# A change to a kernel

A Trainium2 kernel in Tile. Each change is traced through the code before it is run; then its result is given, and at the end why.

## The inputs

From the reference program:

~~~python
D_MODEL = 1024
BATCH = 1
SEQ = 128
DEPTH = 2
DEC_BATCH = 1
DEC_SEQ = 512
PAST_LEN = 256
GRID_W = 64
N_MIXERS = 2
N_HYENA_LAYERS = (DEPTH + 1) // 2
N_ATTN_LAYERS = DEPTH // 2
N_HEADS = 8
N_KV_HEADS = 2
HEAD_DIM = 128
QKV_DIM = (N_HEADS + 2 * N_KV_HEADS) * HEAD_DIM
Q_BLOCK = 128
ROPE_THETA = 10000.0
QK_EPS = 1e-6
HYENA_ORDER = 2
POS_EMB_DIM = 33
FILTER_WIDTH = 64
N_INNER_MLPS = 2
FAST_DECAY_PCT = 0.3
SLOW_DECAY_PCT = 1.5
DECAY_TARGET = 1e-2
MOD_SHIFT = 0.0
D_FF = 2816
LN_EPS = 1e-5
N_MOD = 6
DN_ALPHA = (2 * DEPTH) ** 0.25
DN_BETA = (8 * DEPTH) ** -0.25
kernel_name = 'hybrid_hyena_gqa_diffusion_step'
F32 = jnp.float32
~~~

The reference program's inputs, by name, type and shape:

~~~text
x_prompt: float32 [1, 128, 1024]
x_sample: float32 [1, 512, 1024]
cache_k: float32 [1, 1, 256, 2, 128]
cache_v: float32 [1, 1, 256, 2, 128]
c: float32 [1, 1024]
c_ctx: float32 [1024]
w_mod: float32 [2, 1024, 6144]
b_mod: float32 [2, 6144]
ln_g: float32 [2, 2, 1024]
ln_b: float32 [2, 2, 1024]
hy_in_w: float32 [1, 1024, 3072]
hy_in_b: float32 [1, 3072]
hy_short_w: float32 [1, 3, 3072]
hy_short_b: float32 [1, 3072]
hy_pos_w1: float32 [1, 33, 64]
hy_pos_b1: float32 [1, 64]
hy_pos_w2: float32 [1, 2, 64, 64]
hy_pos_b2: float32 [1, 2, 64]
hy_pos_wout: float32 [1, 64, 2048]
hy_freq: float32 [1, 64]
hy_filt_bias: float32 [1, 1024]
hy_out_w: float32 [1, 1024, 1024]
hy_out_b: float32 [1, 1024]
at_qkv_w: float32 [1, 1024, 1536]
at_qkv_b: float32 [1, 1536]
at_q_gain: float32 [1, 128]
at_k_gain: float32 [1, 128]
at_o_w: float32 [1, 1024, 1024]
at_o_b: float32 [1, 1024]
ff_in_w: float32 [2, 1024, 5632]
ff_in_b: float32 [2, 5632]
ff_conv_w: float32 [2, 3, 5632]
ff_conv_b: float32 [2, 5632]
ff_out_w: float32 [2, 2816, 1024]
ff_out_b: float32 [2, 1024]
~~~

## The kernel

This version passes the check below. Parts that the changes do not touch are left out, as marked.

~~~python
import math
from contextlib import ExitStack
import numpy as np
import concourse.bacc as bacc
import concourse.bass as bass
import concourse.tile as tile
from concourse import bass_utils, mybir
from concourse.masks import make_identity
F32 = mybir.dt.float32
F32R = mybir.dt.float32r
AF = mybir.ActivationFunctionType
ALU = mybir.AluOpType
AX = mybir.AxisListType
P = 128
D = 1024
KD = D // P
L = 512
LC = 128
NT = L + LC
FF = 2816
KF = FF // P
WC = 644
WO = 642
C0 = 514
ALPHA = 4.0 ** 0.25
# ... lines 26 to 33 left out
LAT3 = (0, 1, 2)
REST = (3, 4)
ALL5 = (0, 1, 2, 3, 4)
def shape_constants():
    f4 = np.float32
    def pos(n):
# ... lines 40 to 44 left out
        lo, hi = math.log(1e-2) / 1.5, math.log(1e-2) / 0.3
# ... lines 46 to 71 left out
    cols = np.tile(np.arange(64), L // 64).astype(f4)
# ... lines 73 to 77 left out
    rope = np.stack([cos2, sin2]).reshape(2, 4, P, P).transpose(2, 0, 1, 3).astype(f4)
# ... lines 79 to 81 left out
def laid_out(x):
    def col(a):
        return a.reshape(-1, P).T
    def dup(a):
        return np.concatenate([a, a]).reshape(P, 1)
    parts = [("c", col(x["c"])), ("cc", col(x["c_ctx"])), ("bm0", col(x["b_mod"][0])), ("bm1", col(x["b_mod"][1])),
# ... lines 88 to 95 stand in the diff
    for k, a in parts:
        COLS[k] = (n, n + a.shape[1])
        n += a.shape[1]
    out = {"cols": np.concatenate([a for _, a in parts], 1)}
    fm = np.zeros((P, 4, P), np.float32)
    w1, w2 = x["hy_pos_w1"][0], x["hy_pos_w2"][0]
    for r in range(2):
        fm[64 * r:64 * r + 33, 0, 64 * r:64 * r + 64] = w1
        fm[64 * r:64 * r + 64, 1, 64 * r:64 * r + 64] = w2[0]
        fm[64 * r:64 * r + 64, 2 + r, :] = np.concatenate([w2[1], w2[1]], 1)
# ... lines 106 to 111 stand in the diff
    out["xr"] = xt
    out["w_mod"] = x["w_mod"]
    out["hy_in"] = x["hy_in_w"][0].reshape(KD, P, 12, 256).transpose(2, 1, 0, 3)
    out["ff_in"] = x["ff_in_w"].reshape(2, KD, P, KF, 256).transpose(0, 3, 2, 1, 4)
    out["hy_out"] = x["hy_out_w"][0].reshape(KD, P, D).transpose(1, 0, 2)
    out["at_o"] = x["at_o_w"][0].reshape(KD, P, D).transpose(1, 0, 2)
    out["ff_out"] = x["ff_out_w"].reshape(2, KF, P, 2, 512).transpose(0, 3, 2, 1, 4)
    out["qkv"] = x["at_qkv_w"][0].reshape(KD, P, 3, 512).transpose(2, 1, 0, 3)
    out["qkv_b"] = x["at_qkv_b"]
    g = [x["at_k_gain"][0], x["at_q_gain"][0]]
    out["gains"] = np.concatenate([np.stack([a, a.reshape(64, 2)[:, ::-1].reshape(P)]) for a in g]).reshape(1, 4 * P)
    out["ck"] = x["cache_k"][0, 0].transpose(2, 1, 0)
    out["cv"] = x["cache_v"][0, 0].reshape(2, P, 256).transpose(1, 0, 2)
# ... lines 125 to 130 stand in the diff
        self.n = 0
        self.cst = self.pool(ctx, "cst")
        self.wp = self.pool(ctx, "wp")
        self.sp = self.pool(ctx, "sp")
        self.open_psum()
        self.dram = ctx.enter_context(tc.tile_pool(name="dram", bufs=1, space=bass.MemoryType.DRAM))
    def uid(self, s):
        self.n += 1
        return f"{s}_{self.n}"
    def pool(self, stack, name, side=None, bufs=1, space=None):
        kw = {"space": space} if space else {}
        return stack.enter_context(self.tc.tile_pool(name=name, bufs=bufs, side=side, reuse_waits="tile", **kw))
    def open_psum(self):
        self.psum_stack = ExitStack()
        self.p1 = self.pool(self.psum_stack, "p1", bufs=8, space=bass.MemoryType.PSUM)
    def ps1(self):
        return self.p1.tile([P, 512], F32, tag="p1", name=self.uid("p1"))
    def raw(self, shape):
        return self.wp.tile(shape, F32, tag="raw", name=self.uid("raw"), bufs=3)
# ... lines 150 to 156 stand in the diff
        self.nc.scalar.copy(out=hi, in_=full)
        (lo_eng or self.nc.vector).tensor_tensor(out=lo, in0=full, in1=hi.bitcast(F32), op=ALU.subtract)
    def mm3(self, out, sh, sl, mh, ml, start, stop):
        mm = self.nc.tensor.matmul
        mm(out, lhsT=sh, rhs=mh, start=start, stop=False)
        mm(out, lhsT=sh, rhs=ml, start=False, stop=False)
        mm(out, lhsT=sl, rhs=mh, start=False, stop=stop)
    def vec(self, name):
        a, b = COLS[name]
        return self.cols[:, a:b]
    def setup(self):
        nc, io, cst = self.nc, self.io, self.cst
        self.cols = cst.tile([P, io["cols"].shape[1]], F32, name="cols")
# ... lines 170 to 189 left out
    def ln_g(self, l, j):
        return self.vec("ln_g")[:, (2 * l + j) * 8:(2 * l + j + 1) * 8]
    def ln_b(self, l, j):
        return self.vec("ln_b")[:, (2 * l + j) * 8:(2 * l + j + 1) * 8]
# ... lines 194 to 197 left out
    def mods_units(self, l, rounds):
        nc = self.nc
        for r in rounds:
            ps = None
            for k in range(KD):
                if ps is None:
                    ps = self.ps1()
                raw = self.raw([P, 2048])
                nc.sync.dma_start(out=raw, in_=self.io["w_mod"][l, k * P:(k + 1) * P, r * 2048:(r + 1) * 2048])
                for j in range(4):
                    nc.tensor.matmul(ps[32 * j:32 * j + 32, :], lhsT=self.condT[:, k, :],
                                     rhs=raw[:, j * 512:(j + 1) * 512], start=(k == 0), stop=(k == KD - 1),
                                     skip_group_check=True, tile_position=(0, 32 * j))
                if k == KD - 1:
                    sb = self.small([P, 512])
                    nc.scalar.copy(out=sb, in_=ps)
                    pt = self.ps1()
                    for q in range(4):
                        nc.tensor.transpose(out=pt[:, q * P:(q + 1) * P], in_=sb[:, q * P:(q + 1) * P], identity=self.ident)
                    v = pt.rearrange("p (q j i) -> p i j q", q=4, i=32)
                    for i in range(2):
                        nc.vector.tensor_tensor(
                            out=self.modsT[l][:, i, r * 16:(r + 1) * 16].rearrange("p (j q) -> p j q", q=4),
                            in0=v[:, i], in1=self.vec(f"bm{l}")[:, r * 16:(r + 1) * 16].rearrange("p (j q) -> p j q", q=4),
                            op=ALU.add)
                yield
    def to_dram_rows(self, vecs, n, name):
        nc = self.nc
        ps = self.ps1()
# ... lines 227 to 232 left out
    def derive(self, l):
        nc = self.nc
        v = self.cst.tile([P, 9, 8], F32, tag="derv", name=f"derv{l}", bufs=1)
        tmp = self.cst.tile([P, 8], F32, tag="dtmp", name=f"dtmp{l}", bufs=1)
        for i in range(2):
            nc.vector.tensor_copy(out=v[:, i, :], in_=self.mod(l, i, 2))
            nc.vector.tensor_copy(out=v[:, 2 + i, :], in_=self.mod(l, i, 5))
        nc.vector.tensor_scalar_mul(v[:, 4, :], self.ln_g(l, 0), ALPHA)
        for i in range(2):
            nc.vector.tensor_tensor(out=tmp, in0=self.mod(l, i, 5), in1=self.out_b(l, 1), op=ALU.mult)
            nc.vector.scalar_tensor_tensor(out=v[:, 5 + i, :], in0=self.ln_b(l, 0), scalar=ALPHA, in1=tmp,
                                           op0=ALU.mult, op1=ALU.add)
            if l == 0:
                nc.vector.tensor_tensor(out=v[:, 7 + i, :], in0=self.mod(0, i, 2), in1=self.out_b(0, 0), op=ALU.mult)
        n = 9 if l == 0 else 7
        self.dv = getattr(self, "dv", {})
        self.dv[l] = self.to_dram_rows(v[:, 0:n, :], n, f"dv{l}")
    def derive_next(self):
# ... lines 251 to 254 left out
        for i in range(2):
            nc.vector.tensor_tensor(out=tmp, in0=self.mod(1, i, 2), in1=self.out_b(1, 0), op=ALU.mult)
            nc.vector.scalar_tensor_tensor(out=v[:, 1 + i, :], in0=self.ln_b(0, 1), scalar=ALPHA, in1=tmp,
                                           op0=ALU.mult, op1=ALU.add)
        self.dn = self.to_dram_rows(v, 3, "dn")
    def h_scalars(self, g, b, l, shift, scale, name):
        nc = self.nc
        a = self.cst.tile([P, 2, 8], F32, name=name + "a")
        s = self.cst.tile([P, 2, 8], F32, name=name + "b")
        for i in range(2):
            nc.vector.tensor_tensor(out=a[:, i], in0=self.mod(l, i, scale), in1=g, op=ALU.mult)
# ... lines 266 to 277 stand in the diff
            return h[0], h[1], slice(i * P, (i + 1) * P)
        return h[2], h[3], slice((i - 3) * P, (i - 2) * P)
    def make_h(self, x, i, h, a, b):
        nc = self.nc
        hh, hl, cs = self.h_part(h, i)
        c = 1 if i == 4 else 0
        for q in range(2):
            ps = self.ps1()
            full = self.small([P, 4, P])
            for kk in range(4):
# ... lines 288 to 292 left out
                else:
                    nc.vector.tensor_scalar(out=full[:, kk, :], in0=src, scalar1=a[:, c, k:k + 1], scalar2=b[:, c, k:k + 1],
                                            op0=ALU.mult, op1=ALU.add)
            self.split(full, hh[:, 4 * q:4 * q + 4, cs], hl[:, 4 * q:4 * q + 4, cs])
    def rstd(self, var, out, n, eps_col):
# ... lines 298 to 300 left out
        nc.vector.tensor_scalar_add(ve, var, 1e-5 if eps_col == 0 else 1e-6)
        nc.scalar.activation(sd, ve, AF.Sqrt)
        nc.vector.reciprocal(out=out, in_=sd)
        nc.vector.tensor_tensor(out=sd, in0=out, in1=out, op=ALU.mult)
# ... lines 305 to 316 stand in the diff
        for n in range(2):
            nc.vector.bn_stats(out=st[:, n, :], in_=x[:, n * 512:(n + 1) * 512])
        mv = self.tiny([P, 2], "mv")
        nc.vector.bn_aggr(out=mv, in_=st)
# ... lines 321 to 325 left out
    def fm_load(self, w):
        raw = self.raw([P, KD, 256])
        self.nc.sync.dma_start(out=raw, in_=w)
        return raw
    def fm_weights(self, raw, half):
        wh = self.whl([P, KD, P])
        wl = self.whl([P, KD, P])
        self.split(raw[:, :, half * P:(half + 1) * P], wh, wl, self.nc.gpsimd)
        return wh, wl
    def fm_chunk(self, ws, hh, hl, n):
        ps = self.ps1()
        for k in range(KD):
            self.mm3(ps[:, :n], ws[0][:, k], ws[1][:, k], hh[:, k], hl[:, k], k == 0, k == KD - 1)
        return ps
    def fm_tile(self, raw, half, h):
        ws = self.fm_weights(raw, half)
# ... lines 342 to 354 stand in the diff
        bias = vec[:, o:o + 1]
        for dst, src in ((zs[:, 1:385], ps[0][:, 0:384]), (zs[:, 385:513], ps[1][:, 0:128]), (zs[:, 515:643], ps[1][:, 128:256])):
# ... lines 357 to 432 stand in the diff
        a = self.small([P, n])
        for i, w in enumerate(parts):
            ps = self.ps1()
            nc.tensor.matmul(ps[:, 0:320], lhsT=w, rhs=rhs, start=True, stop=True)
            nc.vector.tensor_scalar(out=a[:, 320 * i:320 * i + 320], in0=ps[:, 0:320], scalar1=b, scalar2=freq,
                                    op0=ALU.add, op1=ALU.mult)
        t = self.small([P, n])
        nc.vector.tensor_scalar(out=t, in0=a, scalar1=1.0 / TWO_PI, scalar2=MAGIC, op0=ALU.mult, op1=ALU.add)
# ... lines 441 to 447 left out
    def filter_mlp(self, fp):
        nc, io = self.nc, self.io
# ... lines 450 to 463 left out
    def filter_consts(self, fp):
        nc, io = self.nc, self.io
# ... lines 466 to 473 left out
    def filter_weights(self, fp, g):
        nc, io = self.nc, self.io
        raw = fp.tile([P, 2, 256], F32, tag="wor", name=f"wor{g}", bufs=2)
# ... lines 477 to 488 left out
    def filter_group(self, fp, g, kst, ws):
        nc = self.nc
        sh, sl, dec, fb = ws
        th, tl, tctx = [], [], None
        for t in (4, 0, 1, 2, 3):
# ... lines 494 to 497 left out
            kt = fp.tile([P, 2, 256], F32, tag="kt", name=f"kt{g}_{t}", bufs=3)
# ... lines 499 to 513 left out
        kst[g] = d
        def piece(j):
            return fp.tile([P, 512], F32, tag="K", name=f"K{g}_{j}", bufs=3)
        for part in range(2):
# ... lines 518 to 533 left out
        for part in range(2):
# ... lines 535 to 538 left out
    def first_h(self, h):
        nc = self.nc
        a, b = self.modsT[0][:, :, 8:16], self.modsT[0][:, :, 0:8]
        for k0 in range(0, KD, 3):
            m = min(3, KD - k0)
            raw = self.raw([P, m, NT])
            nc.sync.dma_start(out=raw, in_=self.io["xt"][:, k0:k0 + m])
            for j in range(m):
                k = k0 + j
                full = self.small([P, NT])
                for i, cs in ((0, slice(0, L)), (1, slice(L, NT))):
                    nc.vector.tensor_scalar(out=full[:, cs], in0=raw[:, j, cs], scalar1=a[:, i, k:k + 1],
# ... lines 551 to 557 stand in the diff
            ch = hy.tile([P, 2, 2, 256], F32R, name=f"dft{nm}h")
            cl = hy.tile([P, 2, 2, 256], F32R, name=f"dft{nm}l")
            for m in range(2):
                t = self.small([P, 2, 256])
                nc.sync.dma_start(out=t, in_=io[key][:, m])
                self.split(t, ch[:, m], cl[:, m])
            cons[nm] = (ch, cl)
        cd = hy.tile([P, 4, P], F32, name="cdft")
        nc.sync.dma_start(out=cd, in_=io["k_cdft"])
# ... lines 567 to 573 left out
        def conv(part, g, half, ps=None):
            if ps is None:
                ps = self.fm_tile(*tile_of(part, g, half), h)
            next(fill, None)
            return self.conv_tile(ps, self.vec("hv"), part * 8 + 2 * g + half, 24)
        class Group:
            pass
        def begin(g):
            q = Group()
            q.eo, q.uc = {}, {}
            q.K = hy.tile([P, 5, 512], F32, tag="K", name=f"Kr{g}")
# ... lines 585 to 591 stand in the diff
            nc.vector.tensor_tensor(out=uc, in0=t1[:, C0:WO], in1=tv[:, C0:WO], op=ALU.mult)
            eo = hy.tile([P, 2, 256], F32, tag="eo", name=self.uid("eo"), bufs=2)
            nc.vector.tensor_tensor(out=eo[:, 0], in0=u[:, 0], in1=u[:, 1], op=ALU.add)
            nc.vector.tensor_tensor(out=eo[:, 1], in0=u[:, 0], in1=u[:, 1], op=ALU.subtract)
            q.eo[half], q.uc[half] = eo, uc
        def turn(q, half):
            if half == 0:
                q.ptc = self.ps1()
                q.pt = [self.ps1(), self.ps1()]
# ... lines 601 to 614 left out
        def spectrum(g, q):
            eh, el, ec = q.e
            K = q.K
            zh = hy.tile([P, 4, 2, 256], F32R, tag="zh", name=self.uid("zh"))
            zl = hy.tile([P, 4, 2, 256], F32R, tag="zl", name=self.uid("zl"))
            def dft(out, m, b0):
                for f in range(2):
                    fs = slice(f * P, (f + 1) * P)
                    for t in range(2):
# ... lines 624 to 631 stand in the diff
                self.split(m1, zh[:, o].rearrange("p f c -> p (f c)"), zl[:, o].rearrange("p f c -> p (f c)"))
            pa = [self.ps1(), self.ps1()]
            dft(pa[0], 0, 0)
            dft(pa[1], 1, 2)
            product(0, 0, pa[0], 2, pa[1], ALU.add)
            product(3, 0, pa[1], 2, pa[0], ALU.subtract)
            pb = [self.ps1(), self.ps1()]
            dft(pb[0], 0, 2)
            dft(pb[1], 1, 0)
            product(2, 1, pb[0], 3, pb[1], ALU.add)
            product(1, 1, pb[1], 3, pb[0], ALU.subtract)
            pc = self.ps1()
# ... lines 644 to 651 stand in the diff
            nc.vector.tensor_tensor(out=m1[:, 1], in0=pc[:, 0:256], in1=ki, op=ALU.mult)
            nc.vector.tensor_tensor(out=m2[:, 1], in0=pc[:, 256:512], in1=kr, op=ALU.mult)
            nc.vector.tensor_tensor(out=yc[:, 0], in0=m1[:, 0], in1=m2[:, 0], op=ALU.add)
            nc.vector.tensor_tensor(out=yc[:, 1], in0=m1[:, 1], in1=m2[:, 1], op=ALU.subtract)
            return zh, zl, yc
        def inverse(g, z, x0s):
            zh, zl, yc = z
            for half in range(2):
                ct = 2 * g + half
                cs = slice(half * P, (half + 1) * P)
                ps, pc = self.ps1(), self.ps1()
                for dst, z0 in ((0, 0), (1, 2)):
                    out = ps[:, dst * 256:(dst + 1) * 256]
                    for m in range(2):
                        for f in range(2):
                            self.mm3(out, zh[:, z0 + m, f, cs], zl[:, z0 + m, f, cs], ih[:, m, f], il[:, m, f],
# ... lines 668 to 676 stand in the diff
                nc.vector.tensor_tensor(out=xy[:, ct, 0:512:2], in0=ye[:, 0], in1=x0[:, 0:512:2], op=ALU.mult)
                nc.vector.tensor_tensor(out=xy[:, ct, 511:0:-2], in0=ye[:, 1], in1=x0[:, 511:0:-2], op=ALU.mult)
                nc.vector.tensor_tensor(out=xy[:, ct, 512:640], in0=pc[:, 0:LC], in1=x0[:, C0:WO], op=ALU.mult)
# ... lines 680 to 685 stand in the diff
                first = [None] * 3
            t1 = conv(1, g, 0, first[0])
            tv = conv(2, g, 0, first[1])
            gated(q, 0, t1, tv)
# ... lines 690 to 692 left out
            turn(q, 0)
            tv = conv(2, g, 1)
            gated(q, 1, t1, tv)
# ... lines 696 to 709 stand in the diff
            got = self.fm_tiles(parts[:3], h, pending) if j == 0 else []
            for half in range(2):
                o = j + half
# ... lines 713 to 722 stand in the diff
    def attention(self, h, hstack, ap, oT, outs, pending, after):
        nc, io, tc = self.nc, self.io, self.tc
        kTh = ap.tile([P, 2, 768], F32R, name="kTh")
# ... lines 726 to 731 left out
        st = ExitStack()
        rp = self.pool(st, "rope")
        qb = rp.tile([P, 1536], F32, name="qkvb")
# ... lines 735 to 741 stand in the diff
            nc.sync.dma_start(out=g.rearrange("p a d -> p (a d)"), in_=io["gains"].broadcast_to([P, 4 * P]))
            for t, nm in enumerate(("k", "q")):
                ta = rp.tile([P, 4, P], F32, name=f"{nm}ta")
                tb = rp.tile([P, 4, P], F32, name=f"{nm}tb")
                nc.gpsimd.tensor_tensor(out=ta, in0=cs, in1=g[:, 2 * t:2 * t + 1].broadcast_to([P, 4, P]), op=ALU.mult)
                nc.gpsimd.tensor_tensor(out=tb, in0=sn, in1=g[:, 2 * t + 1:2 * t + 2].broadcast_to([P, 4, P]), op=ALU.mult)
                gains.append(g[:, 2 * t:2 * t + 1])
                tabs.append((ta, tb))
        def caches():
            cv = self.small([P, 2, 256])
# ... lines 752 to 756 left out
        def act(k, toks):
            r = {}
            for i in toks:
                hh, hl, c = self.h_part(h, i)
                r[i] = (hh[:, k, c], hl[:, k, c])
            return r
        zb = {}
        def biased(c0):
            def done(i, ps):
                z = self.small([P, 4, P])
                nc.vector.tensor_tensor(out=z.rearrange("p h d -> p (h d)"), in0=ps[0], in1=qb[:, c0:c0 + 512], op=ALU.add)
# ... lines 768 to 774 stand in the diff
            nc.vector.tensor_scalar_mul(ss[:, 0:nh], ss[:, 0:nh], 1.0 / P)
            rs = self.tiny([P, nh, 1], f"rs{nh}")
            self.rstd(ss[:, 0:nh], rs.rearrange("p h o -> p (h o)"), nh, 1)
            nc.vector.tensor_tensor(out=z, in0=z, in1=rs.broadcast_to([P, nh, P]), op=ALU.mult)
            if i == 4:
                nc.vector.tensor_tensor(out=z, in0=z, in1=gains[isk].broadcast_to([P, nh, P]), op=ALU.mult)
                return
            ta, tb = tabs[isk]
            nc.gpsimd.tensor_tensor(out=sq.rearrange("p h (d t) -> p h d t", t=2),
# ... lines 784 to 793 left out
        def kv_norm(i):
# ... lines 795 to 804 left out
        def kv_turn(i):
# ... lines 806 to 810 left out
        def q_norm(n, i):
            normed(zb[n * 512, i], 4, i, 1)
        def q_turn(n, i):
            v = turn_heads(zb.pop((n * 512, i)), 4)
            nc.scalar.copy(out=qT[:, 4 * n:4 * n + 4, i * P:(i + 1) * P], in_=v)
        def plan(*items):
            d = {}
            for k, f, *a in items:
                d.setdefault(k, []).append(lambda f=f, a=a: f(*a))
# ... lines 820 to 834 stand in the diff
            pp = self.pool(st2, "pp", side="right", bufs=2)
            sp2 = self.pool(st2, "sp2", bufs=2, space=bass.MemoryType.PSUM)
            self.p1 = self.pool(st2, "spt", bufs=4, space=bass.MemoryType.PSUM)
            def context_scores(grp):
                ps = self.ps1().rearrange("p (h t) -> p h t", h=4)
                pr = pp.tile([P, 4, P], F32, tag="pc", name=self.uid("pc"), bufs=1)
# ... lines 841 to 850 left out
            def context_turn(grp):
                ptc = pp.tile([P, 512], F32, tag="ptc", name=self.uid("ptc"), bufs=1)
                nc.scalar.copy(out=ptc.rearrange("p (h t) -> p h t", h=4), in_=turn_heads(zb["c", grp], 4))
                zb["t", grp] = ptc
            def context_values(grp):
                po = self.ps1()
                nc.tensor.matmul(po, lhsT=vc[:, grp * P:(grp + 1) * P], rhs=zb["t", grp], start=True, stop=True)
                nc.scalar.copy(out=oT[:, 4 * grp:4 * grp + 4, 512:640], in_=po.rearrange("p (h t) -> p h t", h=4))
            heads = {}
# ... lines 860 to 866 stand in the diff
                s = sp2.tile([P, 2, 512], F32, tag="s", name=self.uid("s"))
                for j in range(2):
                    ks = slice(j * 384, (j + 1) * 384)
                    self.mm3(s[:, j, 0:384], qh[:, qs], ql[:, qs], kTh[:, hd // 4, ks], kTl[:, hd // 4, ks], True, True)
                pr = pp.tile([P, 2, 384], F32, tag="pr", name=self.uid("pr"), bufs=3)
# ... lines 872 to 878 left out
            def turned(u, pr, ph, pl):
                for b in range(2):
# ... lines 881 to 884 left out
                    cs = slice((u % 2) * P, (u % 2 + 1) * P)
                    self.split(v, ph[:, 3 * b:3 * b + 3, cs], pl[:, 3 * b:3 * b + 3, cs])
            def values(u, ph, pl):
                hd, qh = u // 4, (u % 4) // 2
# ... lines 889 to 897 left out
            late = None
            for u in range(32):
# ... lines 900 to 907 left out
                if late:
                    values(*late)
                    late = None
                if u % 2 == 1:
                    late = (u, ph, pl)
            values(*late)
        self.open_psum()
    def run(self, outs):
        nc, tc, io = self.nc, self.tc, self.io
        self.setup()
        hstack, xyst, hyst = (ExitStack() for _ in range(3))
        h = self.open_h(hstack)
        kst = {}
        with ExitStack() as st:
# ... lines 922 to 927 left out
            ws = self.filter_weights(fp, 0)
            for _ in m0:
                pass
            for g in range(4):
                nxt = self.filter_weights(fp, g + 1) if g < 3 else None
                self.filter_group(fp, g, kst, ws)
                ws = nxt
                if g == 1:
                    self.first_h(h)
# ... lines 937 to 954 stand in the diff
        with ExitStack() as st:
            gp = self.pool(st, "gbp", side="right")
            gb = [gp.tile([P, D], F32, name=f"gb{i}") for i in range(2)]
            for i in range(2):
# ... lines 959 to 986 stand in the diff
                self.derive_next()
            act = self.act_split(lambda k: hid[:, k], {0: 0, 1: P, 2: 2 * P, 3: 3 * P, 4: C0})
# ... lines 989 to 995 stand in the diff
                y2 = env["bc"].tile([P, D], F32, name="lnb")
                nc.sync.dma_start(out=y2, in_=io["ln_b"].broadcast_to([P, D]))
                def final(i, x):
# ... lines 999 to 1005 stand in the diff
            if l == 1:
                break
            ast = ExitStack()
# ... lines 1009 to 1019 stand in the diff
_OUTS = [(LC, D), (L, D), (LC, 256), (LC, 256)]
def kernel(**inputs):
    nc = bacc.Bacc("TRN2", target_bir_lowering=False, num_devices=1)
# ... lines 1023 to 1025 left out
    io = {n[3:]: nc.dram_tensor(n, a.shape, mybir.dt.from_np(a.dtype), kind="ExternalInput").ap() for n, a in arrays.items()}
    outs = [nc.dram_tensor(f"out_{i}", s, F32, kind="ExternalOutput").ap() for i, s in enumerate(_OUTS)]
    with tile.TileContext(nc) as tc, ExitStack() as ctx:
# ... lines 1029 to 1033 left out
~~~

## The check

Each version is built for the chip and then run in the instruction-level simulator with its race detector on. The run must end, and the outputs must be finite and agree with the reference within bounds. A version can fail by a data race, a semaphore race, a deadlock, NaN or inf, wrong values, a read of memory that it has not written, or a refusal by the build. The simulator fills memory that was never written with NaN and refuses most reads of bytes that still belong to an earlier tile. Tile gives a tile its slot at its first write; tiles of one tag take their slots in the order in which the code first writes them, while other ready work may be reordered; a deadlock over slots is found when the kernel is built.

## Change 1, to the kernel above

~~~diff
--- before.py
+++ after.py
@@ -88,8 +88,6 @@
              ("hv", np.concatenate([col(x["hy_in_b"]), col(x["hy_short_w"]), col(x["hy_short_b"])], 1)),
              ("ln_g", col(x["ln_g"])), ("ln_b", col(x["ln_b"])),
              ("hob", col(x["hy_out_b"])), ("aob", col(x["at_o_b"])), ("fob", col(x["ff_out_b"]))]
-    for l in range(2):
-        parts.append((f"fv{l}", np.concatenate([col(x["ff_in_b"][l]), col(x["ff_conv_w"][l]), col(x["ff_conv_b"][l])], 1)))
     parts += [("fb0", dup(x["hy_pos_b1"][0])), ("fb1", dup(x["hy_pos_b2"][0, 0])), ("fb2", dup(x["hy_pos_b2"][0, 1])),
               ("freq", dup(x["hy_freq"][0]))]
     n = 0
@@ -106,6 +104,8 @@
     out["fmat"] = fm
     wo = x["hy_pos_wout"][0].reshape(64, 2, 4, 256).transpose(0, 2, 1, 3)
     out["wout"] = np.concatenate([wo, wo], 0)
+    out["fv"] = np.stack([np.concatenate([col(x["ff_in_b"][l]), col(x["ff_conv_w"][l]), col(x["ff_conv_b"][l])], 1)
+                          for l in range(2)])
     out["filt_bias"] = x["hy_filt_bias"]
     xt = np.concatenate([x["x_sample"][0], x["x_prompt"][0]], 0)
     out["xt"] = xt.T.reshape(KD, P, NT).transpose(1, 0, 2)
@@ -125,6 +125,46 @@
     out["ln_g"] = x["ln_g"][1, 1].reshape(1, D)
     out["ln_b"] = x["ln_b"][1, 1].reshape(1, D)
     return out
+class TokenPass:
+    def __init__(self, b, act, kt, w, nn, toks, lo_eng):
+        self.b, self.act, self.kt, self.w, self.nn, self.toks, self.lo_eng = b, act, kt, w, nn, toks, lo_eng
+        self.rk, self.wk = 4 // nn, 2 // nn
+        self.parts, self.ws = {}, {}
+        self.raw = None
+        self.next = 0
+    def prep(self, k):
+        b = self.b
+        while self.next <= min(k, self.kt - 1):
+            n = self.next
+            if n % self.rk == 0:
+                m = min(self.rk, self.kt - n)
+                self.raw = b.raw([P, m, self.nn * 512])
+                b.nc.sync.dma_start(out=self.raw, in_=self.w[:, n:n + m, :])
+            if n % self.wk == 0:
+                m = min(self.wk, self.kt - n)
+                self.cur = b.whl([P, m, self.nn * 512]), b.whl([P, m, self.nn * 512])
+                b.split(self.raw[:, n % self.rk:n % self.rk + m, :], *self.cur, self.lo_eng)
+            self.ws[n] = self.cur
+            self.parts[n] = self.act(n, self.toks)
+            self.next += 1
+    def run(self, done, hooks, follow=None, ahead=1):
+        b, kt, nn = self.b, self.kt, self.nn
+        outs = {(i, n): b.ps1() for i in self.toks for n in range(nn)}
+        for k in range(kt):
+            self.prep(k)
+            for f in hooks.get(k, ()):
+                f()
+            self.prep(k + ahead)
+            if follow and k + ahead >= kt:
+                follow.prep(k + ahead - kt)
+            parts, (wh, wl) = self.parts.pop(k), self.ws.pop(k)
+            for i in self.toks:
+                ah, al = parts[i]
+                for n in range(nn):
+                    cs = slice(n * 512, (n + 1) * 512)
+                    b.mm3(outs[i, n], ah, al, wh[:, k % self.wk, cs], wl[:, k % self.wk, cs], k == 0, k == kt - 1)
+        for i in self.toks:
+            done(i, [outs[i, n] for n in range(nn)])
 class Build:
     def __init__(self, ctx, tc, io):
         self.ctx, self.tc, self.nc, self.io = ctx, tc, tc.nc, io
@@ -150,7 +190,9 @@
     def whl(self, shape):
         return self.wp.tile(shape, F32R, tag="whl", name=self.uid("whl"), bufs=6)
     def small(self, shape, dt=F32):
-        return self.sp.tile(shape, dt, tag="small", name=self.uid("small"), bufs=7)
+        return self.sp.tile(shape, dt, tag="small", name=self.uid("small"), bufs=5)
+    def act_tile(self, shape, dt=F32R):
+        return self.sp.tile(shape, dt, tag="act", name=self.uid("act"), bufs=4)
     def tiny(self, shape, tag):
         return self.cst.tile(shape, F32, tag=tag, name=self.uid(tag), bufs=2)
     def split(self, full, hi, lo, lo_eng=None):
@@ -266,12 +308,15 @@
             nc.vector.tensor_tensor(out=s[:, i], in0=self.mod(l, i, scale), in1=b, op=ALU.mult)
             nc.vector.tensor_tensor(out=s[:, i], in0=s[:, i], in1=self.mod(l, i, shift), op=ALU.add)
         return a, s
-    def bcast(self, pool, dram_row):
-        t = pool.tile([P, D], F32, tag="bc", name=self.uid("bc"), bufs=3)
+    def bcast(self, pool, dram_row, bufs=3):
+        t = pool.tile([P, D], F32, tag="bc", name=self.uid("bc"), bufs=bufs)
         self.nc.sync.dma_start(out=t, in_=dram_row.broadcast_to([P, D]))
         return t
-    def open_h(self, stack):
+    def open_h(self, stack, ffn=None):
         hp = self.pool(stack, self.uid("hp"), side="right")
+        if ffn is not None:
+            self.fv = hp.tile([P, 220], F32, name=f"fv{ffn}")
+            self.nc.sync.dma_start(out=self.fv, in_=self.io["fv"][ffn])
         return tuple(hp.tile([P, KD, n], F32R, name=self.uid(s)) for s, n in (("hhA", 384), ("hlA", 384), ("hhB", 256), ("hlB", 256)))
     def h_part(self, h, i):
         if i < 3:
@@ -305,12 +350,12 @@
         nc.vector.tensor_tensor(out=sd, in0=sd, in1=ve, op=ALU.mult)
         nc.vector.tensor_scalar(out=sd, in0=sd, scalar1=-0.5, scalar2=1.5, op0=ALU.mult, op1=ALU.add)
         nc.vector.tensor_tensor(out=out, in0=out, in1=sd, op=ALU.mult)
-    def residual(self, ps, x, g, n):
+    def residual(self, ps, x, g, n, eng):
         nc = self.nc
         t = self.small([P, 512])
         cs = slice(n * 512, (n + 1) * 512)
         nc.vector.tensor_tensor(out=t, in0=ps, in1=g[:, cs], op=ALU.mult)
-        nc.gpsimd.tensor_tensor(out=x[:, cs], in0=x[:, cs], in1=t, op=ALU.add)
+        eng.tensor_tensor(out=x[:, cs], in0=x[:, cs], in1=t, op=ALU.add)
     def layer_norm(self, x):
         nc = self.nc
         st = self.tiny([P, 2, 6], "bnst")
@@ -342,13 +387,13 @@
         return self.fm_chunk(ws, h[0], h[1], 384), self.fm_chunk(ws, h[2], h[3], 256)
     def fm_tiles(self, parts, h, pending):
         ws, a = [], []
-        for p in parts:
+        for j, p in enumerate(parts):
             ws.append(self.fm_weights(*p))
             a.append(self.fm_chunk(ws[-1], h[0], h[1], 384))
-            if pending:
+            if j and pending:
                 pending.pop(0)()
         return [(x, self.fm_chunk(w, h[2], h[3], 256)) for x, w in zip(a, ws)]
-    def conv_tile(self, ps, vec, o, stride):
+    def conv_tile(self, ps, vec, o, stride, odd=False):
         nc = self.nc
         zs = self.zs[self.nz % 3]
         self.nz += 1
@@ -357,76 +402,57 @@
             nc.scalar.activation(dst, src, AF.Identity, bias=bias)
         w = [vec[:, stride * (1 + t) + o:stride * (1 + t) + o + 1] for t in range(3)]
         cb = vec[:, 4 * stride + o:4 * stride + o + 1]
-        t = self.small([P, WO])
+        t = self.act_tile([P, WO], F32) if odd else self.small([P, WO])
         nc.gpsimd.tensor_scalar(out=t, in0=zs[:, 1:1 + WO], scalar1=w[1], scalar2=cb, op0=ALU.mult, op1=ALU.add)
         nc.vector.scalar_tensor_tensor(out=t, in0=zs[:, 0:WO], scalar=w[0], in1=t, op0=ALU.mult, op1=ALU.add)
         nc.vector.scalar_tensor_tensor(out=t, in0=zs[:, 2:2 + WO], scalar=w[2], in1=t, op0=ALU.mult, op1=ALU.add)
         return t
-    def tm_pass(self, act, kt, w, nn, toks, done, lo_eng, hooks={}):
-        nc = self.nc
-        outs = {(i, n): self.ps1() for i in toks for n in range(nn)}
-        cols = nn * 512
-        rk, wk = 4 // nn, 2 // nn
-        raw = wh = wl = None
-        for k in range(kt):
-            for f in hooks.get(k, ()):
-                f()
-            if k % rk == 0:
-                m = min(rk, kt - k)
-                raw = self.raw([P, m, cols])
-                nc.sync.dma_start(out=raw, in_=w[:, k:k + m, :])
-            if k % wk == 0:
-                m = min(wk, kt - k)
-                wh = self.whl([P, m, cols])
-                wl = self.whl([P, m, cols])
-                self.split(raw[:, k % rk:k % rk + m, :], wh, wl, lo_eng)
-            parts = act(k, toks)
-            for i in toks:
-                ah, al = parts[i]
-                for n in range(nn):
-                    cs = slice(n * 512, (n + 1) * 512)
-                    self.mm3(outs[i, n], ah, al, wh[:, k % wk, cs], wl[:, k % wk, cs], k == 0, k == kt - 1)
-        for i in toks:
-            done(i, [outs[i, n] for n in range(nn)])
+    def tm_pass(self, act, kt, w, nn, toks, lo_eng):
+        return TokenPass(self, act, kt, w, nn, toks, lo_eng)
     def act_split(self, full, offs, eng=None):
         def act(k, toks):
             lo = offs[toks[0]]
             hi = offs[toks[-1]] + P
             src = full(k)[:, lo:hi]
-            th = self.small([P, hi - lo], F32R)
-            tl = self.small([P, hi - lo], F32R)
+            th = self.act_tile([P, hi - lo])
+            tl = self.act_tile([P, hi - lo])
             self.split(src, th, tl, eng if toks == LAT3 else None)
             return {i: (th[:, offs[i] - lo:offs[i] - lo + P], tl[:, offs[i] - lo:offs[i] - lo + P]) for i in toks}
         return act
-    def out_projection(self, act, kt, w, xs, gates, finish, hooks=None):
+    def out_passes(self, act, kt, w):
         v, g = self.nc.vector, self.nc.gpsimd
-        def half0(i, ps):
-            self.residual(ps[0], xs[i], gates()[1 if i == 4 else 0], 0)
-        def done(i, ps):
+        if kt == KD:
+            return [self.tm_pass(act, kt, w, 2, LAT3, v), self.tm_pass(act, kt, w, 2, REST, v)]
+        return [self.tm_pass(act, kt, w[0], 1, ALL5, v), self.tm_pass(act, kt, w[1], 1, LAT3, v),
+                self.tm_pass(act, kt, w[1], 1, REST, g)]
+    def out_projection(self, passes, xs, gates, finish, hooks=None):
+        def done(i, ps, n0=None):
             for n, p in enumerate(ps):
-                self.residual(p, xs[i], gates()[1 if i == 4 else 0], n + 2 - len(ps))
-        if kt == KD:
-            wl, nn, at, e1 = w, 2, (0, 2, 4, 6), g
+                self.residual(p, xs[i], gates()[1 if i == 4 else 0], n if n0 is None else n0,
+                              self.nc.vector if i in REST else self.nc.gpsimd)
+        if len(passes) == 2:
+            last, at = done, (0, 2, 4, 6)
         else:
-            wl, nn, at, e1 = w[1], 1, (0, 5, 10, 15), v
-            self.tm_pass(act, kt, w[0], 1, ALL5, half0, v)
-        self.tm_pass(act, kt, wl, nn, LAT3, done, e1, hooks or {})
+            def last(i, ps):
+                done(i, ps, 1)
+            at = (0, 5, 10, 15)
+            passes[0].run(done, {}, passes[1])
+        passes[-2].run(last, hooks or {}, passes[-1])
         steps = {k: [] for k in at}
         for i in range(3):
             steps[at[i]].append(lambda i=i: self.layer_norm(xs[i]))
             steps[at[i + 1]].append(lambda i=i: finish(i, xs[i]))
-        self.tm_pass(act, kt, wl, nn, REST, done, g, steps)
+        passes[-1].run(last, steps)
         for i in REST:
             self.layer_norm(xs[i])
         return [lambda i=i: finish(i, xs[i]) for i in REST]
-    def carry(self, bst, xs, row):
-        nc = self.nc
-        bc = self.pool(bst, self.uid("vb"))
-        v1 = self.bcast(bc, row(0))
-        v2 = [self.bcast(bc, row(1 + i)) for i in range(2)]
-        for i, x in enumerate(xs):
-            nc.gpsimd.tensor_tensor(out=x, in0=x, in1=v1, op=ALU.mult)
-            nc.gpsimd.tensor_tensor(out=x, in0=x, in1=v2[1 if i == 4 else 0], op=ALU.add)
+    def carry(self, xs, row):
+        with ExitStack() as st:
+            bc = self.pool(st, self.uid("vb"))
+            for r, op, part in ((0, ALU.mult, xs), (1, ALU.add, xs[:4]), (2, ALU.add, xs[4:])):
+                t = self.bcast(bc, row(r), 1)
+                for x in part:
+                    self.nc.gpsimd.tensor_tensor(out=x, in0=x, in1=t, op=op)
     def sin_layer(self, parts, rhs, b, freq):
         nc = self.nc
         n = len(parts) * 320
@@ -551,7 +577,7 @@
                                             scalar2=b[:, i, k:k + 1], op0=ALU.mult, op1=ALU.add)
                 self.split(full[:, 0:384], h[0][:, k], h[1][:, k])
                 self.split(full[:, 384:640], h[2][:, k], h[3][:, k], nc.gpsimd if k % 2 else None)
-    def hyena(self, h, xy, fill, kst, hy):
+    def hyena(self, h, xy, fill, kst, hy, ready, before):
         nc, io = self.nc, self.io
         cons = {}
         for nm, key in (("f", "k_fwd"), ("i", "k_inv")):
@@ -585,7 +611,7 @@
             nc.sync.dma_start(out=q.K, in_=kst[g])
             return q
         def gated(q, half, t1, tv):
-            u = self.small([P, 2, 256])
+            u = self.act_tile([P, 2, 256], F32)
             nc.vector.tensor_tensor(out=u[:, 0], in0=t1[:, 0:512:2], in1=tv[:, 0:512:2], op=ALU.mult)
             nc.vector.tensor_tensor(out=u[:, 1], in0=t1[:, 511:0:-2], in1=tv[:, 511:0:-2], op=ALU.mult)
             uc = hy.tile([P, P], F32, tag="uc", name=self.uid("uc"), bufs=2)
@@ -624,8 +650,8 @@
                         self.mm3(out[:, f * 256:(f + 1) * 256], fh[:, m, t, fs], fl[:, m, t, fs],
                                  eh[:, b0 + t], el[:, b0 + t], t == 0, t == 1)
             def product(o, ka, a, kb, b, op):
-                m1 = hy.tile([P, 512], F32, tag="m", name=self.uid("m"), bufs=3)
-                m2 = hy.tile([P, 512], F32, tag="m", name=self.uid("m"), bufs=3)
+                m1 = self.act_tile([P, 512], F32)
+                m2 = self.act_tile([P, 512], F32)
                 nc.vector.tensor_tensor(out=m1, in0=a, in1=K[:, ka], op=ALU.mult)
                 nc.vector.tensor_tensor(out=m2, in0=b, in1=K[:, kb], op=ALU.mult)
                 nc.vector.tensor_tensor(out=m1, in0=m1, in1=m2, op=op)
@@ -644,8 +670,8 @@
             for m in range(2):
                 nc.tensor.matmul(pc[:, m * 256:(m + 1) * 256], lhsT=cd[:, m], rhs=ec, start=True, stop=True)
             yc = hy.tile([P, 2, 256], F32, tag="yc", name=self.uid("yc"))
-            m1 = hy.tile([P, 2, 256], F32, tag="m", name=self.uid("m"), bufs=3)
-            m2 = hy.tile([P, 2, 256], F32, tag="m", name=self.uid("m"), bufs=3)
+            m1 = self.act_tile([P, 2, 256], F32)
+            m2 = self.act_tile([P, 2, 256], F32)
             kr, ki = K[:, 4, 0:256], K[:, 4, 256:512]
             nc.vector.tensor_tensor(out=m1[:, 0], in0=pc[:, 0:256], in1=kr, op=ALU.mult)
             nc.vector.tensor_tensor(out=m2[:, 0], in0=pc[:, 256:512], in1=ki, op=ALU.mult)
@@ -668,9 +694,9 @@
                                      m == 0 and f == 0, m == 1 and f == 1)
                 for m in range(2):
                     nc.tensor.matmul(pc[:, 0:LC], lhsT=yc[:, m, cs], rhs=cd[:, 2 + m], start=(m == 0), stop=(m == 1))
-                T = self.small([P, 256])
+                T = self.act_tile([P, 256], F32)
                 nc.scalar.copy(out=T, in_=ps[:, 256:512])
-                ye = self.small([P, 2, 256])
+                ye = self.act_tile([P, 2, 256], F32)
                 nc.vector.tensor_tensor(out=ye[:, 0], in0=ps[:, 0:256], in1=T, op=ALU.add)
                 nc.vector.tensor_tensor(out=ye[:, 1], in0=ps[:, 0:256], in1=T, op=ALU.subtract)
                 x0 = x0s[half]
@@ -680,6 +706,10 @@
         z, x0s = {}, {}
         for g in range(4):
             q = begin(g)
+            if g == 3:
+                for _ in fill:
+                    pass
+                ready()
             if g == 0:
                 first = self.fm_tiles([tile_of(1, 0, 0), tile_of(2, 0, 0), tile_of(1, 0, 1)], h, [])
             else:
@@ -696,14 +726,16 @@
             x0s[g] = [conv(0, g, 0)]
             turn(q, 1)
             x0s[g].append(conv(0, g, 1))
+            if g == 3:
+                before()
             z[g] = spectrum(g, q)
-        for _ in fill:
-            pass
         return lambda: inverse(3, z[3], x0s[3])
-    def ffn_in(self, l, h, hid, fill, pending):
+    def ffn_in(self, l, h, hid, fill, pending, late):
         nc = self.nc
         w = self.io["ff_in"][l]
         for j in range(0, KF, 2):
+            if j == 4:
+                late()
             rg = self.fm_load(w[j // 2])
             rv = self.fm_load(w[11 + j // 2])
             parts = [(rg, 0), (rv, 0), (rg, 1), (rv, 1)]
@@ -713,10 +745,10 @@
                 pg, pv = (got[2 * half + t] if 2 * half + t < len(got) else None for t in range(2))
                 pg = pg or self.fm_tile(rg, half, h)
                 next(fill, None)
-                tg = self.conv_tile(pg, self.vec(f"fv{l}"), o, 44)
+                tg = self.conv_tile(pg, self.fv, o, 44)
                 nc.scalar.activation(tg, tg, AF.Gelu_apprx_tanh)
                 pv = pv or self.fm_tile(rv, half, h)
-                tv = self.conv_tile(pv, self.vec(f"fv{l}"), 22 + o, 44)
+                tv = self.conv_tile(pv, self.fv, 22 + o, 44, True)
                 nc.vector.tensor_tensor(out=hid[:, o, :], in0=tg, in1=tv, op=ALU.mult)
         for _ in fill:
             pass
@@ -735,7 +767,7 @@
         gains, tabs = [], []
         def prepare():
             nc.sync.dma_start(out=qb, in_=io["qkv_b"].broadcast_to([P, 1536]))
-            cs, sn = self.small([P, 4, P]), self.small([P, 4, P])
+            cs, sn = self.act_tile([P, 4, P], F32), self.act_tile([P, 4, P], F32)
             nc.sync.dma_start(out=cs, in_=io["k_rope"][:, 0])
             nc.sync.dma_start(out=sn, in_=io["k_rope"][:, 1])
             g = rp.tile([P, 4, P], F32, name="gains")
@@ -768,7 +800,7 @@
                 zb[c0, i] = z
             return done
         def normed(z, nh, i, isk):
-            sq = self.small([P, nh, P])
+            sq = self.act_tile([P, nh, P], F32)
             ss = self.tiny([P, 4], "ss")
             for j in range(nh):
                 nc.scalar.activation(sq[:, j], z[:, j], AF.Square, accum_out=ss[:, j:j + 1])
@@ -820,15 +852,12 @@
             return d
         w = io["qkv"]
         v = nc.vector
-        self.tm_pass(act, KD, w[2], 1, LAT3, biased(1024), v,
-                     plan((2, pending[0]), (3, prepare), (4, pending[1]), (6, caches)))
-        self.tm_pass(act, KD, w[2], 1, REST, biased(1024), v,
-                     plan((0, kv_norm, 0), (2, kv_norm, 1), (3, kv_turn, 0), (4, kv_norm, 2), (6, kv_turn, 1)))
-        self.tm_pass(act, KD, w[0], 1, ALL5, biased(0), v,
-                     plan((0, kv_norm, 3), (1, kv_turn, 2), (1, kv_norm, 4), (2, kv_turn, 3), (3, kv_turn, 4)))
-        self.tm_pass(act, KD, w[1], 1, ALL5, biased(512), v,
-                     plan((0, q_norm, 0, 0), (1, q_norm, 0, 1), (2, q_turn, 0, 0), (2, q_norm, 0, 2), (3, q_turn, 0, 1),
-                          (3, q_norm, 0, 3), (4, q_turn, 0, 2), (4, q_norm, 0, 4), (5, q_turn, 0, 3), (6, q_turn, 0, 4)))
+        ps = [self.tm_pass(act, KD, w[c], 1, toks, v) for c, toks in ((2, LAT3), (2, REST), (0, ALL5), (1, ALL5))]
+        ps[0].run(biased(1024), plan((2, pending[0]), (3, prepare), (4, pending[1]), (6, caches)), ps[1])
+        ps[1].run(biased(1024), plan((0, kv_norm, 0), (2, kv_norm, 1), (3, kv_turn, 0), (4, kv_norm, 2), (6, kv_turn, 1)), ps[2])
+        ps[2].run(biased(0), plan((0, kv_norm, 3), (1, kv_turn, 2), (1, kv_norm, 4), (2, kv_turn, 3), (3, kv_turn, 4)), ps[3])
+        ps[3].run(biased(512), plan((0, q_norm, 0, 0), (1, q_norm, 0, 1), (2, q_turn, 0, 0), (2, q_norm, 0, 2), (3, q_turn, 0, 1),
+                                    (3, q_norm, 0, 3), (4, q_turn, 0, 2), (4, q_norm, 0, 4), (5, q_turn, 0, 3), (6, q_turn, 0, 4)))
         hstack.close()
         self.psum_stack.close()
         with ExitStack() as st2:
@@ -860,7 +889,7 @@
             def scores(u):
                 hd, qb = divmod(u, 4)
                 if qb == 0:
-                    heads[hd] = [pp.tile([P, 512], F32R, tag=t, name=self.uid(t)) for t in ("qh", "ql")]
+                    heads[hd] = [self.act_tile([P, 512]) for _ in range(2)]
                     self.split(qT[:, hd, 0:512], *heads[hd])
                 qh, ql = heads[hd]
                 qs = slice(qb * P, (qb + 1) * P)
@@ -937,18 +966,19 @@
         xyp = self.pool(xyst, "xyp")
         xy = xyp.tile([P, KD, NT], F32, name="xy")
         hy = self.pool(hyst, "hy")
-        last = self.hyena(h, xy, self.mods_units(0, (1, 2)), kst, hy)
+        act = self.act_split(lambda k: xy[:, k], {i: i * P for i in range(5)})
+        passes = self.out_passes(act, KD, io["hy_out"])
+        last = self.hyena(h, xy, self.mods_units(0, (1, 2)), kst, hy, lambda: self.derive(0), lambda: passes[0].prep(1))
         hstack.close()
-        self.derive(0)
         xp = self.pool(self.ctx, "xp", side="right")
         xs = [xp.tile([P, D], F32, name=f"x{i}") for i in range(5)]
         hstack, bst = ExitStack(), ExitStack()
         env = {}
-        def open_ln(dram, row, fields):
+        def open_ln(dram, row, fields, ffn=None):
             env["bc"] = self.pool(bst, self.uid("bc"))
-            env["gates"] = [self.bcast(env["bc"], dram[row + i:row + i + 1, :]) for i in range(2)]
+            env["gates"] = [self.bcast(env["bc"], dram[row + i:row + i + 1, :], 2 if fields else 3) for i in range(2)]
             if fields:
-                env["h"] = self.open_h(hstack)
+                env["h"] = self.open_h(hstack, ffn)
                 env["a"], env["b"] = self.h_scalars(*fields)
         def finish(i, x):
             self.make_h(x, i, env["h"], env["a"], env["b"])
@@ -959,28 +989,22 @@
                 nc.sync.dma_start(out=gb[i], in_=self.dv[0][7 + i:8 + i, :].broadcast_to([P, D]))
             for i in range(5):
                 nc.sync.dma_start(out=xs[i], in_=io["xr"][i * P:(i + 1) * P, :])
-                nc.gpsimd.tensor_scalar(out=xs[i], in0=xs[i], scalar1=ALPHA, scalar2=0.0, op0=ALU.mult, op1=ALU.add)
-                nc.gpsimd.tensor_tensor(out=xs[i], in0=xs[i], in1=gb[1 if i == 4 else 0], op=ALU.add)
+                nc.vector.scalar_tensor_tensor(out=xs[i], in0=xs[i], scalar=ALPHA, in1=gb[1 if i == 4 else 0],
+                                               op0=ALU.mult, op1=ALU.add)
         def hook():
             last()
             hyst.close()
-            open_ln(self.dv[0], 0, (self.ln_g(0, 0), self.ln_b(0, 0), 0, 3, 4, "s01"))
-        act = self.act_split(lambda k: xy[:, k], {i: i * P for i in range(5)}, nc.gpsimd)
-        pending = self.out_projection(act, KD, io["hy_out"], xs, lambda: env["gates"], finish, {6: [hook]})
+            open_ln(self.dv[0], 0, (self.ln_g(0, 0), self.ln_b(0, 0), 0, 3, 4, "s01"), 0)
+        pending = self.out_projection(passes, xs, lambda: env["gates"], finish, {6: [hook]})
         bst.close()
         xyst.close()
-        def then_carry(pending, row):
-            def both(f=pending[-1]):
-                f()
-                st = ExitStack()
-                self.carry(st, xs, row)
-                st.close()
-            return pending[:-1] + [both]
-        pending = then_carry(pending, lambda i: self.dv[0][4 + i:5 + i, :])
+        def carry(d):
+            return lambda: self.carry(xs, lambda i: d[i:i + 1, :])
+        late = carry(self.dv[0][4:7])
         for l in range(2):
             hst = ExitStack()
             hid = self.pool(hst, f"hid{l}").tile([P, KF, WO], F32, name=f"hid{l}")
-            self.ffn_in(l, env["h"], hid, self.mods_units(1, (0, 1, 2)) if l == 0 else iter(()), pending)
+            self.ffn_in(l, env["h"], hid, self.mods_units(1, (0, 1, 2)) if l == 0 else iter(()), pending, late)
             hstack.close()
             if l == 0:
                 self.derive(1)
@@ -989,7 +1013,7 @@
             w = io["ff_out"][l]
             if l == 0:
                 open_ln(self.dv[0], 2, (self.ln_g(0, 1), self.ln_b(0, 1), 1, 0, 1, "s10"))
-                pending = self.out_projection(act, KF, w, xs, lambda: env["gates"], finish)
+                pending = self.out_projection(self.out_passes(act, KF, w), xs, lambda: env["gates"], finish)
             else:
                 open_ln(self.dv[1], 2, None)
                 y1 = self.bcast(env["bc"], io["ln_g"])
@@ -999,7 +1023,7 @@
                     nc.vector.tensor_tensor(out=x, in0=x, in1=y1, op=ALU.mult)
                     nc.vector.tensor_tensor(out=x, in0=x, in1=y2, op=ALU.add)
                     nc.sync.dma_start(out=outs[0] if i == 4 else outs[1][i * P:(i + 1) * P, :], in_=x)
-                for f in self.out_projection(act, KF, w, xs, lambda: env["gates"], final):
+                for f in self.out_projection(self.out_passes(act, KF, w), xs, lambda: env["gates"], final):
                     f()
             bst.close()
             hst.close()
@@ -1009,11 +1033,11 @@
             oT = self.pool(ast, "oTp").tile([P, 8, NT], F32, name="oT")
             with ExitStack() as st:
                 self.attention(env["h"], hstack, self.pool(st, "ap"), oT, outs, pending,
-                               lambda: then_carry([lambda: None], lambda i: self.dn[i:i + 1, :])[0]())
-            open_ln(self.dv[1], 0, (self.ln_g(1, 0), self.ln_b(1, 0), 1, 3, 4, "s11"))
+                               carry(self.dn))
+            open_ln(self.dv[1], 0, (self.ln_g(1, 0), self.ln_b(1, 0), 1, 3, 4, "s11"), 1)
             act = self.act_split(lambda k: oT[:, k], {i: i * P for i in range(5)})
-            pending = self.out_projection(act, KD, io["at_o"], xs, lambda: env["gates"], finish)
-            pending = then_carry(pending, lambda i: self.dv[1][4 + i:5 + i, :])
+            pending = self.out_projection(self.out_passes(act, KD, io["at_o"]), xs, lambda: env["gates"], finish)
+            late = carry(self.dv[1][4:7])
             bst.close()
             ast.close()
         self.psum_stack.close()
~~~

### Trace

1. Hunks in order.
- `laid_out`: `fv0`/`fv1` leave `cols` and become DRAM input `fv`, shape [2, 128, 220].
- `TokenPass`: the old `tm_pass` split into `prep` (tags `raw`, `whl`, `act`) and `run` (tag `p1`), with `ahead=1`.
- `small` goes from 7 to 5 slots; new tag `act` has 4 slots in pool `sp`.
- `bcast` takes `bufs`; `open_h` loads `self.fv`.
- `residual` takes its add engine.
- `fm_tiles` pops `pending` at j = 1, 2; `conv_tile(odd)` draws from `act`.
- `act_split` draws `th`, `tl` from `act`; `out_passes`/`out_projection` chain passes; `carry` uses one `bc` slot.
- `hyena`: `u`, `m1`, `m2`, `T`, `ye` move to `act`; at g = 3 `fill` is drained, `ready()` and `before()` are called.
- `ffn_in`: `late()` at j = 4, reads `self.fv`.
- `attention`: `cs`, `sn`, `sq`, `qh`/`ql` move to `act`; passes chained.
- `run`: `ready` is `derive(0)`, `before` is `passes[0].prep(1)`; `xs` scaling becomes one VectorE instruction; `hooks` stays `{6: [hook]}`.

2. `fv`. Five blocks of 44 columns make 220. `conv_tile` reads at most column `4 * 44 + 43` = 219. The DMA in `open_h` is traced in `open_ln(..., 0)` and `open_ln(..., 1)`, each before the matching `ffn_in`. In bounds and written first.

3. `derive(0)` at g = 3. It reads `mod(0, i, 2)` and `mod(0, i, 5)`, written by rounds 1 and 2 of `mods_units`. `for _ in fill: pass` stands directly before `ready()`, so both rounds are traced ahead of the read.

4. What does `before()` hold? `passes[0]` has `nn = 2`, `toks = LAT3`, so `rk = 2`, `wk = 1`. `prep(1)` runs n = 0 and n = 1.
- n = 0: one `raw` tile [128, 2, 1024], two `whl` tiles, and `act(0)`: `th0`, `tl0`, each [128, 384].
- n = 1: two `whl` tiles, and `act(1)`: `th1`, `tl1`.
The splits read `xy[:, 0]` and `xy[:, 1]`, channels 0 and 1 of `inverse(0)`; that call is in lines left out. The tally is 4 of 6 `whl` slots and 4 of 4 `act` slots.

5. Who frees those four? Their last readers are `b.mm3(outs[i, n], ah, al, ...)` in `passes[0].run`. At k = 0, `th0[:, 0:128]` feeds `outs[0, 0]`, `outs[0, 1]`; `th0[:, 128:256]` feeds `outs[1, *]`; `th0[:, 256:384]` feeds `outs[2, *]`. `tl0` is read by the third matmul of each `mm3`. So `th0` and `tl0` come free only after all six `outs` tiles have a bank, and those banks stay held until k = 7 and `done`. `th1`, `tl1` need the same six.

6. What is traced between? `z[g] = spectrum(g, q)` follows `before()`.
- `pa = [ps1(), ps1()]`: two banks, written by `dft`.
- `product(0, 0, pa[0], 2, pa[1], ALU.add)`: `m1 = self.act_tile([P, 512], F32)` is the fifth live `act` tile. It is first written after `th0..tl1` in code order and finds no slot.
- `pb`: two more banks; `pc`: one more. Each is read only by `tensor_tensor` instructions whose outputs are `m1`, `m2` from `act`.
Can the scheduler run the k = 0 matmuls early and so free `th0`? All these PSUM tiles share tag `p1` with `bufs=8`, and tiles of one tag are first written in code order. `pa[0]`, `pa[1]`, `pb[0]`, `pb[1]`, `pc` therefore take banks before `outs[0, 0]`. That leaves 8 − 5 = 3 banks at best: `outs[0, 0]`, `outs[0, 1]`, `outs[1, 0]`. `outs[1, 1]` needs a ninth.
The cycle: `outs[1, 1]` needs one of `pa`/`pb`/`pc` released; these need `m1` written; `m1` needs an `act` slot; the slots need `outs[1, 1]`, `outs[2, 0]`, `outs[2, 1]` written. Demand is 5 + 6 = 11 banks against 8. The three early `outs` cannot finish either, since k = 2 needs `th2`, which comes later still in the `act` order. In the passing code `m1`, `m2` had their own tag `m` and no operand tile was held over `spectrum`. This is a slot deadlock on every schedule.

7. The hook at k = 6. `last()` is `inverse(3, ...)`, writing `xy[:, 6]` and `xy[:, 7]` (`ct = 2 * 3 + half`). The old loop ran hooks before `act(k, toks)`. The new loop at k = 5 calls `self.prep(k + ahead)`, that is `prep(6)`, which splits `xy[:, 6, 0:384]` one trip before the hook is traced. No earlier line writes channel 6. This is a read of unwritten memory, met only in simulation. `xy[:, 7]` is prepared after the hook at k = 6 and is sound.

8. `act` inside plain passes. Trip k holds the pair for k and the pair for k + 1: four slots; the pair for k + 2 waits for the matmuls of k, which depend on nothing later. At k = kt − 1, `follow.prep(0)` takes the pair freed by kt − 2. `whl`: for `nn = 2` two pairs live, for `nn = 1` two pairs of two k each; 4 of 6 slots.

9. `fm_tiles` and `late`. With three parts, j = 1 and j = 2 pop both `pending` entries before the return line reads `h[2]`, `h[3]`. `late()` at j = 4 changes `xs` after both `finish` calls. `carry` cycles one `bc` slot: multiply all five, add row 1 to `xs[:4]`, row 2 to `xs[4]`, the arithmetic of the old version.

10. `residual` and `done`. For `nn = 2`, n = 0, 1 cover both halves; for three passes `passes[0]` uses half 0 and `last` passes `n0 = 1`. The PSUM read stays on VectorE; the GpSimd add has SBUF operands only, as the Trainium skill's "PSUM — Partial Sum Buffer" requires of that engine. The new `scalar_tensor_tensor` computes `ALPHA * x + gb` with both inputs starting at partition 0.

11. Attention. `cs`, `sn` are consumed within `prepare`; `sq` lives within `normed`; here `act(k, toks)` slices `h` and takes no slot. `qh`, `ql`: two per head, so two heads fit in four slots. `small` at 5 must hold up to five `zb` tiles plus helpers; `turn_heads`, `kv_norm` and `kv_turn` are left out, so that count cannot be closed.

12. Space. `sp` grows by two slots of about 2.5 KiB; `hy` loses 6 KiB of tag `m`, `cols` loses 1760 bytes. The total cannot be formed from the printed lines.

13. Weighing. Step 6 gives a cycle between tags `act` and `p1` that follows from printed lines and holds on every schedule; a deadlock over slots is found when the kernel is built. The unwritten read of `xy[:, 6]` in step 7 is also certain but lies behind the build. The forecast is a deadlock reported at build, in `spectrum(3)`.

Verdict before the run: it deadlocks (chance of passing: 2 in 100).

### Result

The version deadlocked.

~~~text
DeadlockException: Deadlock detected!
Tile raw_456_3567 (needed by I-3568, InstDMACopy from kernel.py::142) is waiting for a slot of tag 'raw' of pool 'wp' (bufs=3); all of that tag's slots are held by raw_413_3308, raw_422_3362, raw_431_3416.
Tile whl_418_3336 (needed by I-3338, InstTensorCopy from kernel.py::199) is waiting for a slot of tag 'whl' of pool 'wp' (bufs=6); all of that tag's slots are held by whl_381_3147, whl_382_3148, whl_385_3155, whl_386_3156, whl_414_3310, whl_415_3311.
Tile act_393_3191 (needed by I-3193, InstTensorTensor from kernel.py::655) is waiting for a slot of tag 'act' of pool 'sp' (bufs=4); all of that tag's slots are held by act_383_3151, act_384_3152, act_387_3159, act_388_3160.
Tile p1_410_3287 (needed by I-3299, InstMatmult from kernel.py::203) is waiting for a slot of tag 'p1' of pool 'p1' (bufs=8); all of that tag's slots are held by p1_391_3165, p1_392_3166, p1_397_3205, p1_398_3206, p1_403_3245, p1_407_3284, p1_408_3285, p1_409_3286.
If the tiles on a line above must be live at the same time, raise bufs= for their tag or give some of them another tag.
  line 1052, in kernel: with tile.TileContext(nc) as tc, ExitStack() as ctx:
~~~

## Trying a fix

Step 6: act_383 to act_388 are prep(1)'s operands, act_393 is spectrum's first m1, p1_391 to p1_403 are pa, pb, pc, and p1_410 is outs[1, 1]. Calling before() after spectrum breaks the cycle. Step 7's early read of xy[:, 6] needs the hook at 5.

~~~diff
--- before.py
+++ after.py
@@ -727,7 +727,7 @@
             turn(q, 1)
             x0s[g].append(conv(0, g, 1))
+            z[g] = spectrum(g, q)
             if g == 3:
                 before()
-            z[g] = spectrum(g, q)
         return lambda: inverse(3, z[3], x0s[3])
     def ffn_in(self, l, h, hid, fill, pending, late):
@@ -996,5 +996,5 @@
             hyst.close()
             open_ln(self.dv[0], 0, (self.ln_g(0, 0), self.ln_b(0, 0), 0, 3, 4, "s01"), 0)
-        pending = self.out_projection(passes, xs, lambda: env["gates"], finish, {6: [hook]})
+        pending = self.out_projection(passes, xs, lambda: env["gates"], finish, {5: [hook]})
         bst.close()
         xyst.close()
~~~

Spectrum's products now take act slots before the four held operands, so pa, pb and pc drain first. At k = 5 the hook's T and ye take the pair of trip 4, and six outs plus ps and pc make eight banks; prep(6) then reads a written channel. No space is added. The risk is a hidden fault, chiefly small at five slots in left-out attention lines. A pass is more likely than not. Chance of passing: 72 in 100.

The patched version passed the check.

The check passes, so the patch cures the fault for the check; the patched version was not run on a chip. `prep(1)` stays traced inside `hyena`, but its `act` tiles now come behind the spectrum's, which gives up preparing them ahead of `spectrum(3)`. Giving `m1` and `m2` back their tag `m` was another place to mend, at a cost in space, but it was not tried. The move of the hook was not tested alone.

## Why change 1 failed

The rule is the check's: tiles of one tag are first written in the order of the code. A tile held for a later reader therefore stands in front of everything of its tag that is traced in between, and no reordering lets that reader's banks in `p1` go first. In the kernel before the change, `m1` and `m2` had tag `m`, and no `act_split` tile of the output projection was held over `spectrum`.

The second fault, found by the trace and never run, falls under another rule: a channel of `xy` has to be written before the split that reads it. The old loop ran a trip's hooks before `act(k, toks)`. The new one splits for k + 1 at the end of trip k's preparation, so the hook belongs one trip earlier.

On a chip. The build stops while the instructions are being ordered, so no program exists and nothing reaches a chip.

The trace in hindsight. Step 6 decided it, on the tally of step 4, and the message bears out both counts. That the left-out call of `inverse(0)` writes `xy[:, 0]` and `xy[:, 1]` first is borne out by the patched version, which still calls `prep(1)` before the output projection runs.

Step 8 counts in code order: "for `nn = 2` two pairs live", 4 of 6 `whl` slots. The message shows three pairs holding all six, because the pair for k = 2 was split ahead of the stalled matmuls. Four is what a trip holds in code order, not a cap.

Step 7's unwritten read was not met in a run, since the build stopped first and the patch mended both together. Steps 11 and 12 left open the count of `small` and the space; the patched version, with `small` still at 5 and no pool made smaller, shows that both suffice.

To carry over. When a prefetch is traced early, list for each of its tags the tiles of that tag first written after the prefetched tiles and before their last reader, and count the PSUM banks that reader needs on top of those held in between. When a loop starts preparing k + 1 ahead, recheck the trip at which each hook writes data that the preparation reads.
